# A change to a kernel

A Trainium2 kernel in Tile for eight cores. Each change is traced through the code before it is run; then its result is given, and at the end why.

## The inputs

From the reference program:

~~~python
D_MODEL = 1024
BATCH = 1
SEQ = 1024
DEPTH = 1
POOL_WINDOWS = (2, 4, 8, 16)
POOL_GROUPS = len(POOL_WINDOWS)
POOL_GROUP_DIM = D_MODEL // 8
POOL_WIDTH = POOL_GROUPS * POOL_GROUP_DIM
SGU_CHUNK = 128
SGU_HEADS = 8
SGU_WIDTH = D_MODEL
SGU_HEAD_DIM = SGU_WIDTH // SGU_HEADS
N_BRANCHES = 2
IN_WIDTH = POOL_WIDTH + 2 * SGU_WIDTH + N_BRANCHES * D_MODEL
SPLITS = (POOL_WIDTH,
          POOL_WIDTH + SGU_WIDTH,
          POOL_WIDTH + 2 * SGU_WIDTH,
          POOL_WIDTH + 2 * SGU_WIDTH + D_MODEL)
N_EXPERTS = 16
CAPACITY_FACTOR = 2
D_EXPERT = 2 * D_MODEL
ALPHA = (2 * DEPTH) ** 0.25
BETA = (8 * DEPTH) ** -0.25
LN_EPS = 1e-5
kernel_name = "hybrid_pool_sgu_ec_moe_deepnorm"
_drawn_inputs = setup_float32
def setup_float32(seed: int = 0) -> dict:
    key = jax.random.key(0)
    ks = jax.random.split(key, 24)
    def nrm(k, shape, scale):
        return jax.random.normal(k, shape, jnp.float32) * scale
    L, D = DEPTH, D_MODEL
    return {
        "x": nrm(ks[0], (BATCH, SEQ, D), 1.0),
        "in_ln_g": 1.0 + nrm(ks[1], (D,), 0.01),
        "in_ln_b": nrm(ks[2], (D,), 0.01),
        "w_in": nrm(ks[3], (L, D, IN_WIDTH), D ** -0.5),
        "b_in": nrm(ks[4], (L, IN_WIDTH), 0.01),
        "pool_w": nrm(ks[5], (L, POOL_GROUPS, POOL_GROUP_DIM, POOL_GROUP_DIM), POOL_GROUP_DIM ** -0.5),
        "pool_scale": 1.0 + nrm(ks[6], (L, POOL_WIDTH), 0.1),
        "sgu_ln_g": 1.0 + nrm(ks[7], (L, SGU_WIDTH), 0.01),
        "sgu_ln_b": nrm(ks[8], (L, SGU_WIDTH), 0.01),
        "sgu_w": nrm(ks[9], (L, SGU_HEADS, SGU_CHUNK, SGU_CHUNK), 0.5 * SGU_CHUNK ** -0.5),
        "sgu_b": 1.0 + nrm(ks[10], (L, SGU_HEADS, SGU_CHUNK), 0.1),
        "p_a": nrm(ks[11], (L, POOL_WIDTH, D), BETA * POOL_WIDTH ** -0.5),
        "p_b": nrm(ks[12], (L, SGU_WIDTH, D), BETA * SGU_WIDTH ** -0.5),
        "w_out": nrm(ks[13], (L, D, D), BETA * D ** -0.5),
        "ln1_g": 1.0 + nrm(ks[14], (L, D), 0.01),
        "ln1_b": nrm(ks[15], (L, D), 0.01),
        "w_router": nrm(ks[16], (L, D, N_EXPERTS), D ** -0.5),
        "w_gate": nrm(ks[17], (L, N_EXPERTS, D, D_EXPERT), D ** -0.5),
        "w_up": nrm(ks[18], (L, N_EXPERTS, D, D_EXPERT), D ** -0.5),
        "w_down": nrm(ks[19], (L, N_EXPERTS, D_EXPERT, D), BETA * D_EXPERT ** -0.5),
        "ln2_g": 1.0 + nrm(ks[20], (L, D), 0.01),
        "ln2_b": nrm(ks[21], (L, D), 0.01),
    }
def setup_float32(seed=0):
    import zlib
    import numpy as np
    out = dict(_drawn_inputs(seed))
    spreads = {}
    factors = {'in_ln_g': 4.703,
     'in_ln_b': 5.425,
     'b_in': 8.0,
     'pool_scale': 3.679,
     'sgu_ln_g': 8.0,
     'sgu_ln_b': 8.0,
     'sgu_b': 4.91,
     'ln1_g': 5.102,
     'ln1_b': 5.657,
     'ln2_g': 5.907,
     'ln2_b': 5.493}
    for name, (base, spread) in spreads.items():
        noise = np.random.default_rng([zlib.crc32(name.encode()), seed]).standard_normal(out[name].shape)
        drawn = base * np.exp(spread * noise) if base else spread * noise
        out[name] = __import__('jax').numpy.asarray(drawn.astype(out[name].dtype))
    for name, factor in factors.items():
        out[name] = (out[name] * factor).astype(out[name].dtype)
    return out
def setup_inputs():
    return {k: jnp.asarray(v).astype(jnp.bfloat16) for k, v in setup_float32(0).items()}
~~~

## The kernel

This version passes the check below. Parts that the changes do not touch are left out, as marked.

~~~python
from contextlib import ExitStack
import numpy as np
import ml_dtypes
import concourse.bass as bass
from concourse import mybir
from concourse.kernels.custom_comms.operand import DstId, remote_transfer
from concourse.libnrt import PhysicalAddress, get_dma_mask_from_physical, logical_to_physical_core_id
F32, BF16, F16 = mybir.dt.float32, mybir.dt.bfloat16, mybir.dt.float16
ALU = mybir.AluOpType
ACT = mybir.ActivationFunctionType
AX = mybir.AxisListType
ALPHA = 2.0 ** 0.25
EPS = 1e-5
GROUPS = [list(range(8))]
NRING = 10
NS = 52
ON_ACT, ON_DVE = (0, 1, 3, 5), (2, 4, 6)
def input_shard_spec():
    ax = ("core_a", "core_b", "hbm")
    return {
        "w_gate": (None, ax, None, None),
        "w_up": (None, ax, None, None),
        "w_down": (None, ax, None, None),
        "p_a": (None, None, "hbm"),
        "p_b": (None, None, "hbm"),
        "sgu_w": (None, "hbm", None, None),
        "sgu_b": (None, "hbm", None),
        "sgu_ln_g": (None, "hbm"),
        "sgu_ln_b": (None, "hbm"),
        "pool_w": (None, "hbm", None, None),
        "pool_scale": (None, "hbm"),
    }
def _tables():
# ... lines 34 to 51 left out
    for R in range(8):
        sel[:, 0, 518 + R] = sum(128 if q in ON_DVE else 64 for q in range(R)) + (448 - 64 * R if R in ON_ACT else 0)
    for c in range(8):
        for e in range(2):
# ... lines 56 to 70 left out
    bf = ml_dtypes.bfloat16
    return square, half, pool, sel.reshape(256, 526).astype(bf), cs.reshape(148, NS).astype(bf)
def kernel(tc, ins, outs):
    nc = tc.nc
    V, S, G, T = nc.vector, nc.scalar, nc.gpsimd, nc.tensor
# ... lines 76 to 84 left out
    with ExitStack() as ctx:
        cp = ctx.enter_context(tc.tile_pool(name="const", bufs=1))
        ring = ctx.enter_context(tc.tile_pool(name="ring", bufs=NRING))
        apool = ctx.enter_context(tc.tile_pool(name="act", bufs=1))
        class AP:
            def tile(self, shape, dt, name, tag=None):
                return apool.tile(shape, dt, name=name, tag=tag or name, bufs={"f4": 3, "c2": 8}.get(tag, 1))
        ap = AP()
        tp = ctx.enter_context(tc.tile_pool(name="tmp", bufs=2))
        pp = ctx.enter_context(tc.tile_pool(name="ps", bufs=8, space=bass.MemoryType.PSUM))
        def bank(shape=(128, 512), dt=F32):
            return pp.tile(list(shape), dt, name="bank", tag="bank")
        wz = cp.tile([128, 128], BF16, name="wz")
        V.memset(wz[:], 0.0)
        def warm(n):
            ps = bank((128, 4, 128))
            for i in range(n):
                T.matmul(ps[:], wz[:], wz[:].rearrange("p (o c) -> p o c", o=1).broadcast_to([128, 4, 128]), start=(i == 0), stop=(i == n - 1))
        warm(12)
        ld = nc.sync.dma_start
        xm = ap.tile([128, 2, 1024], BF16, name="xm", tag="f4")
        xh = ap.tile([32, 1024], BF16, name="xh", tag="c2")
# ... lines 107 to 109 left out
        hf = cp.tile([128, 128], F16, name="hf")
# ... lines 111 to 115 left out
        poolt = ap.tile([128, 1056], F16, name="poolt", tag="pa1")
        prow = ap.tile([1, 1056], F16, name="prow", tag="yb")
        ld(prow[:], pool_d[bass.ds(pid, 1), :])
        cst = cp.tile([74, NS], BF16, name="cst")
        ld(cst[:], cs_d[bass.ds(par * 74, 74), :])
        mhalf = cp.tile([128, 1], F32, name="mhalf")
        G.memset(mhalf[:], -0.5)
        ones16 = cp.tile([128, 128], F16, name="ones16")
        G.memset(ones16[:], 1.0)
        rows = cp.tile([74, 128], BF16, name="rows")
        r0 = 0
        for src in (ins["b_in"][0, :], ins["in_ln_g"][:], ins["in_ln_b"][:], ins["sgu_ln_g"][0, :],
                    ins["pool_scale"][0, :], ins["ln1_g"][0, :], ins["ln1_b"][0, :]):
# ... lines 129 to 131 left out
        sq = cp.tile([128, 256], BF16, name="sq")
        ld(sq[:], square_d[:, :])
        S.preload_act_table(ACT.Gelu_apprx_tanh)
        def kview(src):
            return src.rearrange("(k p) c -> p k c", p=128)
        def slot(dt=BF16):
            return ring.tile([128, 4096], dt, name="wchunk", tag="w")
        def v3(t, o, k, c):
            return t[:, o:o + k * c].rearrange("p (k c) -> p k c", k=k)
        def ldw(dst, src, step=1):
            for k in range(0, src.shape[1], step):
                ld(dst[:, k:k + step, :], src[:, k:k + step, :])
# ... lines 144 to 148 left out
        vbias = cp.tile([1, 512], BF16, name="vbias")
        ld(vbias[:], ins["b_in"][0:1, bass.ds(par * 512 + 1536, 512)])
        ldw(wv[:, 4:8], wvs[:, 4:8], 2)
        sgw = cp.tile([128, 4, 128], BF16, name="sgw")
# ... lines 153 to 156 left out
        sgb = cp.tile([1, 512], BF16, name="sgb")
        ld(sgb[:], ins["sgu_b"][0:1].rearrange("o h p -> o (h p)"))
        bcv = cp.tile([128, 512], BF16, name="bcv")
# ... lines 160 to 166 left out
        pw = cp.tile([128, 2, 128], BF16, name="pw")
        ld(pw[:], ins["pool_w"][0].rearrange("g c d -> c g d"))
        wr = cp.tile([128, 8, 16], BF16, name="wr")
# ... lines 170 to 183 left out
        selt = cp.tile([32, 526], BF16, name="selt")
        ld(selt[:], sel_d[bass.ds(pid * 32, 32), :])
        def cols(t, i):
            return t[:, 512 * i:512 * i + 512]
        srcs = []
        for e in range(2):
# ... lines 190 to 193 left out
        def slabs():
            for i, s_ in enumerate(srcs):
                src = kview(s_)
                dst = v3(slot(), 0, src.shape[1], src.shape[2])
                chunks.append(dst)
                step = (1 if i < 10 else 2) * src.shape[1] // 8
                for k in range(0, src.shape[1], step):
                    yield dst[:, k:k + step, :], src[:, k:k + step, :]
        gen = slabs()
        def pump(n, gate=None):
            for i in range(n):
                nxt = next(gen, None)
                if nxt is None:
                    return
                if i == 0 and gate is not None:
                    V.tensor_copy(nxt[0][:, 0, 0:1], gate)
                ld(*nxt)
        def prefetch(n=1):
            pump(4 * n)
        pump(8 * (NRING - 7))
        ident, iota_row = sq[:, 0:128], sq[:, 128:256]
        id16 = hf[:]
        ones_row = cp.tile([1, 128], BF16, name="ones_row")
        V.memset(ones_row[:], 1.0)
        big = cp.tile([128, 1920], BF16, name="big")
        wcol = cp.tile([128, 2], BF16, name="wcol")
        G.memset(wcol[:, 0:1], -0.5)
        G.memset(wcol[:, 1:2], -1.0)
        str_ = cp.tile([128, 2, 6], F32, name="vstat_r")
        aall = cp.tile([32, 8, 128], BF16, name="aall")
        rall = cp.tile([16, 8, 128], BF16, name="rall")
        hall = [cp.tile([128, 8, 512], F16, name="hall%d" % i) for i in range(2)]
        yall = [[cp.tile([128, 8, 512 // (e + 1)], BF16, name="yall%d%d" % (e, i)) for i in range(2 + e)] for e in range(2)]
        yall[1] += [cp.tile([128, 8, 128], BF16, name="yall1%d" % i) for i in (3, 4)]
        zr = yall[1][0][:, 0:4, :].bitcast(F16).rearrange("p a b -> p (a b)")
        yr = yall[1][1][:, 0:6, :].bitcast(F16).rearrange("p a b -> p (a b)").rearrange("p (j k t) -> p j k t", j=2, k=6)
        shared = [t[:] for t in (str_, aall, rall, *hall, *yall[0], *yall[1])]
        cc = ctx.enter_context(tc.collective(replica_groups=GROUPS, shared_outs=shared, sems=20))
        def pair_send(sem, moves):
            per = 16 // len(moves)
            for arm in tc.SwitchCoreId([mybir.EngineType.Pool], n=128):
                pa = PhysicalAddress.from_phys((int(arm) % 128) ^ 1)
                cc.remote_dma_fused([
                    remote_transfer(dst_ids=[DstId(rid=pa.rid, pnc=pa.pnc)],
                                    dma_engine_mask=((1 << per) - 1) << (per * i),
                                    remote_sem=sem.sem, src=s, dst=d) for i, (d, s) in enumerate(moves)])
        def all_send(sem, dst, src):
            return cc.remote_dma_broadcast_einops(dst[:], src[:], remote_sem=sem, repeat="R p f -> S p R f")
        for i in range(3):
            ps = bank((128, 352))
            T.matmul(ps[:], ones16[0:1, :], prow[:, 352 * i:352 * i + 352], start=True, stop=True)
            S.copy(poolt[:, 352 * i:352 * i + 352], ps[:])
        warm(5)
        pcol_ps = bank((128, NS))
        T.matmul(pcol_ps[:], rows[:], cst[:], start=True, stop=True)
        pcol = cp.tile([128, NS], F32, name="pcol")
        S.copy(pcol[:], pcol_ps[:])
        def add_eps(st, p, n, eps=EPS):
            V.tensor_scalar(st[0:p, 2:3], st[0:p, 2:3], n * eps, None, ALU.add)
        def rstd_of(mv, p):
            r = tp.tile([128, 1], F32, name="rstd")
            G.tensor_tensor(r[0:p], mv[0:p, 1:2], mhalf[0:p], ALU.pow)
            return r
        def ln_stats(x, p, gate=None):
            st = tp.tile([128, 2, 6], F32, name="bnst")
            for i in range(2):
                if gate is not None:
                    V.tensor_copy(st[0:p, i, 0:1], gate[i])
                V.bn_stats(st[0:p, i, :], x[0:p, 512 * i:512 * i + 512])
                if i == 0:
                    add_eps(st[:, 0, :], p, 1024)
            mv = tp.tile([128, 2], F32, name="mv", bufs=3)
            V.bn_aggr(mv[0:p], st[0:p].rearrange("p a b -> p (a b)"))
            return mv, rstd_of(mv, p)
        hT = ap.tile([128, 8, 288], F16, name="hT", tag="hx")
        xn = ap.tile([128, 2, 1024], F16, name="xn", tag="f4")
        xnh = ap.tile([32, 1024], F16, name="xnh", tag="c2")
        def norm_in(j, x, xo, n, gate=None):
            mv, rs = ln_stats(x, n, gate)
            V.tensor_scalar(xo, x, mv[0:n, 0:1], rs[0:n, 0:1], ALU.subtract, ALU.mult)
            for i in range(2):
                ps = bank((128, 4, n), F16)
                for k in range(4):
                    T.transpose(ps[:, k, :], xo[:, 512 * i + 128 * k:512 * i + 128 * k + 128], id16[0:n, 0:n])
                for kk in range(4):
                    k = 4 * i + kk
                    g, b, o = pcol[:, 14 + k:15 + k], pcol[:, 22 + k:23 + k], hT[:, k, 128 * j:128 * j + n]
                    if i == 0:
                        S.activation(o, ps[:, kk, :], ACT.Identity, bias=b, scale=g)
                    else:
                        V.tensor_scalar(o, ps[:, kk, :], g, b, ALU.mult, ALU.add)
            return mv
        def proj_v(j):
            ps = bank()
            for k in range(8):
                T.matmul(ps[:], hT[:, k, 128 * j:128 * j + 128], wv[:, k, :], start=(k == 0), stop=False)
            T.matmul(ps[:], ones_row[:], vbias[:], start=False, stop=True)
            S.activation(gv[:, j, :], ps[:], ACT.Gelu_apprx_tanh)
            V.bn_stats(vst[:, j, :], gv[:, j, :])
            add_eps(vst[:, j, :], 128, 512)
        gv = ap.tile([128, 2, 512], F32, name="gv", tag="f4")
        vst = ap.tile([128, 2, 6], F32, name="vst")
# ... lines 296 to 298 left out
        wsT = ap.tile([128, 4, 128], BF16, name="wsT")
        ps = bank((128, 4, 128), BF16)
        for j in range(4):
            T.transpose(ps[:, j, :], sgw[:, j, :], ident)
        S.copy(wsT[:].rearrange("q h (x i) -> q i h x", i=4), ps[:].rearrange("q i (h x) -> q i h x", h=4))
        proj_v(1)
        norm_in(2, xh[:], xnh[:], 32, [xn[0:32, 1, 0:1], xn[0:32, 1, 1:2]])
        G.tensor_scalar(pcol[:, 30:36], pcol[:, 30:36], 0.5 / ALPHA, None, ALU.mult)
        pump(9)
        pair_send(cc.sems[0], [(str_[:, 1 - j, :], vst[:, j, :]) for j in range(2)])
        aT = ap.tile([128, 2, 2, 144], F32, name="aT")
        edge = poolt[:, 1024:1056].rearrange("p (j e) -> p j e", j=2)
        for g in range(2):
# ... lines 312 to 314 left out
            b = pcol[:, g:g + 1]
            S.activation(aT[:, g, :, 8:136], ps[:, 0:256].rearrange("p (j t) -> p j t", j=2), ACT.Identity, bias=b)
            halo = ps[:, 256:288].rearrange("p (j t) -> p j t", j=2)
            V.scalar_tensor_tensor(aT[:, g, :, 0:8], halo[:, :, 0:8], b, edge[:, :, 0:8], ALU.add, ALU.mult)
            V.scalar_tensor_tensor(aT[:, g, :, 136:144], halo[:, :, 8:16], b, edge[:, :, 8:16], ALU.add, ALU.mult)
        C = ap.tile([128, 4, 128], F32, name="C", tag="c2")
        ps = bank((128, 4, 128))
# ... lines 322 to 324 left out
        S.mul(C[:], ps[:], 0.5 / ALPHA)
        def projT(dst, w, func, bias, scale=1.0):
            for j in range(4):
                ps = bank((128, 256))
                for k in range(8):
                    T.matmul(ps[:], w[:, k, 128 * j:128 * j + 128], hT[:, k, 0:256], start=(k == 0), stop=(k == 7))
                S.activation(dst[:, j, :], ps[:], func, bias=bias[:, j:j + 1], scale=scale)
        uT = ap.tile([128, 4, 256], F16, name="uT", tag="c2")
        projT(uT, wu, ACT.Gelu_apprx_tanh, pcol[:, 2:6])
        ta = ap.tile([128, 4, 256], F16, name="ta", tag="c2")
        tb = ap.tile([128, 4, 256], F16, name="tb", tag="c2")
# ... lines 336 to 339 left out
        G.affine_select(big[:, 896:1024], big[:, 896:1024], pattern=[[1, 128]], compare_op=ALU.is_ge, fill=-1e-37, base=0, channel_multiplier=-1)
        cc.wait_inc(cc.sems[0], 16, acquire=[str_[:]])
        vn = ap.tile([128, 2, 512], F16, name="vn", tag="c2")
        for j in range(2):
            sa = tp.tile([128, 2, 6], F32, name="vsa")
            V.tensor_copy(sa[:, 0, :], vst[:, j, :])
            V.tensor_copy(sa[:, 1, :], str_[:, j, :])
            mv = tp.tile([128, 2], F32, name="mv", bufs=3)
# ... lines 348 to 350 left out
        y = ap.tile([128, 2, 6, 128], F16, name="y", tag="yb")
        wins = poolt[:, 0:1024].rearrange("p (s j t) -> p s j t", s=4, j=2)
        pa = ap.tile([128, 2, 2, 128], F16, name="pa")
        for g in range(2):
            E = G if g == 0 else V
            sc = ap.tile([128, 3, 2, 144], F32, name="psum%d" % g, tag="f4")
# ... lines 357 to 367 left out
        for j in range(2):
# ... lines 369 to 371 left out
            mt = tp.tile([128, 4, 128], F16, name="mt")
# ... lines 373 to 375 left out
        ps = bank((128, 2, 2, 128))
# ... lines 377 to 381 left out
        slot_col = cp.tile([128, 1], F32, name="slot_col")
        iota_ps = bank((128, 128), BF16)
        T.transpose(iota_ps[:], iota_row, ident)
        V.tensor_copy(slot_col[:], iota_ps[:, 0:1])
        projT(tb, wgb, ACT.Tanh, pcol[:, 10:14], 0.5)
        wexp = ap.tile([128, 1], F32, name="wexp")
        S.activation(wexp[:], tb[:, 3, 255:256], ACT.Exp)
        mg = ap.tile([128, 2, 4, 128], F16, name="mg", tag="c2")
        mps = [bank((128, 2, 2, 128)) for c in range(4)]
        for c in range(4):
# ... lines 392 to 394 left out
            for k in range(4):
                T.matmul(mps[c][:, 1], wpb[:, k, cs], y[:, :, k, :], start=False, stop=False)
        cc.wait_inc(cc.sems[1], 16, acquire=[yall[1][1][:]])
        zp = [bank(), bank()]
        zs = ap.tile([128, 1024], F16, name="zs", tag="c2")
        def send_part(c):
            for i in range(2):
                T.matmul(zp[i][:], mg[:, 1, c, :], wo[:, c, 512 * i:512 * i + 512], start=(c == 0), stop=(c == 3))
        for c in range(4):
# ... lines 404 to 408 left out
            t1 = tp.tile([128, 2, 128], F32, name="t1", tag="th")
            t2 = tp.tile([128, 2, 128], F32, name="t2", tag="sg")
# ... lines 411 to 417 left out
        send_part(3)
        S.copy(zs[:, 0:512], zp[0][:])
        V.tensor_copy(zs[:, 512:1024], zp[1][:])
        pair_send(cc.sems[2], [(zr, zs[:])])
        lrow = [tp.tile([1, 1024], BF16, name="lrow", tag="th"), tp.tile([1, 1024], BF16, name="lrow", tag="sg")]
        for t, nm in zip(lrow, ("ln2_g", "ln2_b")):
            ld(t[:], ins[nm][0:1, :])
        pump(8 * 6 - 9, zs[:, 1023:1024])
        wrg = ap.tile([128, 8, 16], F16, name="wrg")
        lb = ap.tile([128, 8, 128], F16, name="lb", tag="c2")
# ... lines 428 to 431 left out
        for i in range(2):
            for k in range(4):
                T.matmul(z[i][:], mg[:, 0, k, :], wo[:, k, 512 * i:512 * i + 512], start=(k == 0), stop=False)
            for k in range(4):
                T.matmul(z[i][:, 128 * k:128 * k + 128], hT[:, 4 * i + k, 0:128], id16, start=False, stop=False)
        pump(8)
        cps = bank((128, 32))
# ... lines 439 to 442 left out
        csc = ap.tile([128, 32], F32, name="csc")
        S.copy(csc[:], cps[:])
        cc.wait_inc(cc.sems[2], 16, acquire=[yall[1][0][:]])
        zst = ap.tile([128, 2, 6], F32, name="zst")
        zc = ap.tile([128, 1024], F16, name="zc", tag="c2")
        for i in range(2):
            T.matmul(z[i][:], id16, zr[:, 512 * i:512 * i + 512], start=False, stop=True)
        warm(2)
        V.bn_stats(zst[:, 0, :], z[0][:])
        add_eps(zst[:, 0, :], 128, 1024, EPS / ALPHA ** 2)
        S.copy(zc[:, 512:1024], z[1][:])
        S.copy(zc[:, 0:512], z[0][:])
        V.bn_stats(zst[:, 1, :], z[1][:])
        zT = ap.tile([128, 8, 128], F16, name="zT", tag="c2")
        for i in (1, 0):
            ps = bank((128, 4, 128), F16)
            for k in range(4):
                T.transpose(ps[:, k, :], zc[:, 512 * i + 128 * k:512 * i + 128 * k + 128], id16)
            S.copy(zT[:, 4 * i:4 * i + 4, :], ps[:])
        warm(2)
        mv = tp.tile([128, 2], F32, name="mv", bufs=3)
        V.bn_aggr(mv[:], zst[:].rearrange("p a b -> p (a b)"))
        rs = rstd_of(mv, 128)
        nb = ap.tile([128, 1], F32, name="nb")
        V.scalar_tensor_tensor(nb[:], mv[:, 0:1], -1.0, rs[:], ALU.mult, ALU.mult)
        nrm = ap.tile([128, 1024], F16, name="nrm", tag="c2")
        lt = ap.tile([128, 16], F32, name="lt")
        V.scalar_tensor_tensor(lt[:], csc[:, 0:16], nb[:], csc[:, 16:32], ALU.mult, ALU.add)
        lps = bank((128, 16))
        for k in range(8):
            T.matmul(lps[:], zT[:, k, :], wrg[:, k, :], start=(k == 0), stop=(k == 7))
        warm(4)
        def row_bc(row, i):
            ps = bank()
            T.matmul(ps[:], ones_row[:], row[:, 512 * i:512 * i + 512], start=True, stop=True)
            return ps
        bcp = [row_bc(lrow[0], i) for i in range(2)]
        lg = ap.tile([128, 16], F32, name="lg")
        V.scalar_tensor_tensor(lg[:], lps[:], rs[:], lt[:], ALU.mult, ALU.add)
        S.activation(nrm[:, 0:512], z[0][:], ACT.Identity, bias=nb[:], scale=rs[:])
        nmax = ap.tile([128, 1], F32, name="nmax")
        V.tensor_reduce(nmax[:], lg[:], AX.X, ALU.max, negate=True)
        ex = ap.tile([128, 16], F32, name="ex")
        es = ap.tile([128, 1], F32, name="es")
        S.activation(ex[:], lg[:], ACT.Exp, bias=nmax[:], accum_out=es[:])
        nbx = ap.tile([128, 1], F32, name="nbx")
        G.tensor_scalar(nbx[:], es[:], 0.0, nb[:], ALU.mult, ALU.add)
        S.activation(nrm[:, 512:1024], z[1][:], ACT.Identity, bias=nbx[:], scale=rs[:])
        nT = ap.tile([128, 8, 128], F16, name="nT", tag="c2")
        for i in range(2):
            ps = bank((128, 4, 128), F16)
            for k in range(4):
                T.transpose(ps[:, k, :], nrm[:, 512 * i + 128 * k:512 * i + 128 * k + 128], id16)
            S.copy(nT[:, 4 * i:4 * i + 4, :], ps[:])
        er = ap.tile([128, 1], F32, name="er")
        V.reciprocal(er[:], es[:])
        aff = ap.tile([128, 16], F32, name="aff")
        V.tensor_scalar(aff[:], ex[:], er[:], 1e-30, ALU.mult, ALU.max)
        a12 = ap.tile([128, 32], BF16, name="a12")
        V.tensor_scalar(a12[:, 0:16], ex[:], er[:], 1e-30, ALU.mult, ALU.max)
        res = ap.tile([128, 16], F32, name="res")
        V.scalar_tensor_tensor(res[:], a12[:, 0:16], 128.0, aff[:], ALU.mult, ALU.add)
        V.scalar_tensor_tensor(a12[:, 16:32], a12[:, 0:16], -129.0, res[:], ALU.mult, ALU.add)
        ps = bank((32, 128), BF16)
        T.transpose(ps[:], a12[:], ident)
        arow = ap.tile([32, 128], BF16, name="arow")
        V.tensor_copy(arow[:], ps[:])
        i0 = all_send(cc.sems[3], aall, arow)
        i1 = [all_send(cc.sems[(4, 16)[i]], hall[i], nrm[:, 512 * i:512 * i + 512]) for i in range(2)]
        bcp += [row_bc(lrow[1], i) for i in range(2)]
        warm(5)
        bc2 = {}
        for j, nm in enumerate(("ln2_g", "ln2_b")):
            bc2[nm] = ap.tile([128, 1024], BF16, name="bc_" + nm, tag="c2")
            S.copy(bc2[nm][:, 0:512], bcp[2 * j][:])
            V.tensor_copy(bc2[nm][:, 512:1024], bcp[2 * j + 1][:])
        cc.wait_inc(cc.sems[3], i0, acquire=[aall[:]])
        aflat = aall[:].rearrange("p a b -> p (a b)")
        P = ap.tile([128, 2, 8, 128], F16, name="P", tag="f4")
        rank = [ap.tile([128, 8], F32, name="rank%d" % e) for e in range(2)]
        nacol = ap.tile([128, 8, 2], F32, name="nacol")
        acol_ps = bank((128, 8, 6))
        signs = [ap.tile([128, 2, 8], F32, name="signs%d" % e) for e in range(2)]
        diag = [ap.tile([128, 8], F32, name="diag%d" % e) for e in range(2)]
# ... lines 527 to 529 left out
        abc1 = ap.tile([128, 1024], F32, name="abc1", tag="pa1")
        def ranks1(c):
            R, Q = (6, 7, 5, 4)[c], c
            for h, lo, hi, sc in ((0, 0, 128 * R, 1.0 + 2.0 ** -18), (1, 128 * R + 128, 1024, 1.0 - 2.0 ** -18)):
                if hi > lo:
                    cmp = tp.tile([128, 896], BF16, name="cmpa")
                    S.activation(cmp[:, 0:hi - lo], abc1[:, lo:hi], ACT.Sign, bias=nacol[:, R, 1:2], scale=sc,
                                 accum_out=signs[1][:, h, R:R + 1])
            for q, lo, hi in ((R, R, R + 1), (Q, 0, 8)):
                cmp = tp.tile([128, 1024], BF16, name="cmpd")
                V.scalar_tensor_tensor(cmp[:, 0:128 * (hi - lo)], abc1[:, 128 * lo:128 * hi], nacol[:, q, 1:2],
                                       big[:, 896 - 128 * (q - lo):][:, 0:128 * (hi - lo)], ALU.add, ALU.is_gt,
                                       accum_out=(diag[1] if q == R else rank[1])[:, q:q + 1])
            V.tensor_scalar(P[:, 1, Q, :], iota_row, rank[1][:, Q:Q + 1], None, ALU.is_equal)
            if c == 3:
                sm = ap.tile([128, 4], F32, name="sm")
                V.tensor_tensor(sm[:], signs[1][:, 0, 4:8], signs[1][:, 1, 4:8], ALU.add)
                V.tensor_scalar(sm[:], sm[:], 0.5, 448.0, ALU.mult, ALU.add)
                V.tensor_tensor(rank[1][:, 4:8], sm[:], diag[1][:, 4:8], ALU.add)
                for R in range(4, 8):
                    V.tensor_scalar(P[:, 1, R, :], iota_row, rank[1][:, R:R + 1], None, ALU.is_equal)
        def ranks(e):
            abc = ap.tile([128, 1024], F32, name="abc0", tag="hx")
            for i in range(2):
                ps = bank()
                T.matmul(ps[:], selt[:, 128 * e:128 * e + 128], aflat[:, 512 * i:512 * i + 512], start=True, stop=True)
                if i == 0:
                    S.copy(abc[:, 0:512], ps[:])
                else:
                    V.tensor_copy(abc[:, 512:1024], ps[:])
            if e == 0:
                for R in range(8):
                    T.matmul(acol_ps[:, R, :], aall[:, R, :], selt[:, 256:262], start=True, stop=True)
                S.copy(nacol[:], acol_ps[:, :, 4:6])
                aps = [bank(), bank()]
                for i in range(2):
                    T.matmul(aps[i][:], selt[:, 128:256], aflat[:, 512 * i:512 * i + 512], start=True, stop=True)
                warm(4)
            sg, dg = signs[e], diag[e]
            cnt = [bank((128, 8)), bank((128, 8))]
            for i, (lo, hi) in enumerate(((0, 3), (3, 8))):
                T.matmul(cnt[i][:, lo:hi], ones_row[:], selt[0:1, 518 + lo:518 + hi], start=True, stop=False)
            def beaten(R, cmp):
                for J in range(R + 1, 8):
                    T.matmul(cnt[J >= 3][:, J:J + 1], cmp[:, 128 * (J - R - 1):128 * (J - R)], wcol[:, (R in ON_DVE) * 1:(R in ON_DVE) + 1],
                             start=False, stop=(R, J) in ((1, 2), (6, 7)))
                warm(2 - (R > 2))
            def on_dve(R, n):
                cmp = tp.tile([128, 1024], BF16, name="cmpd")
                V.scalar_tensor_tensor(cmp[:, 0:n], abc[:, 128 * R:128 * R + n], nacol[:, R, e:e + 1], big[:, 896:896 + n],
                                       ALU.add, ALU.is_gt, accum_out=dg[:, R:R + 1])
                return cmp[:, 128:]
            def on_act(R):
                cmp = tp.tile([128, 896], BF16, name="cmpa")
                S.activation(cmp[:, 0:896 - 128 * R], abc[:, 128 * R + 128:1024], ACT.Sign, bias=nacol[:, R, e:e + 1],
                             scale=1.0 - 2.0 ** -18, accum_out=sg[:, 0, R:R + 1])
                return cmp
            def finish(lo, hi):
                rk = rank[e][:, lo:hi]
                V.scalar_tensor_tensor(rk, sg[:, 0, lo:hi], 0.5, cnt[lo >= 3][:, lo:hi], ALU.mult, ALU.add)
                V.tensor_tensor(rk, rk, dg[:, lo:hi], ALU.add)
                for R in range(lo, hi):
                    V.tensor_scalar(P[:, e, R, :], iota_row, rank[e][:, R:R + 1], None, ALU.is_equal)
            a0, d2 = on_act(0), on_dve(2, 768)
            on_dve(0, 128)
            on_dve(1, 128)
            beaten(0, a0)
            a1 = on_act(1)
            beaten(1, a1)
            beaten(2, d2)
            d4, a3 = on_dve(4, 512), on_act(3)
            finish(0, 3)
            beaten(3, a3)
            beaten(4, d4)
            a5 = on_act(5)
            on_dve(3, 128)
            on_dve(5, 128)
            beaten(5, a5)
            d6 = on_dve(6, 256)
            on_dve(7, 128)
            beaten(6, d6)
            finish(3, 8)
            return aps
        def gather(e):
            pe = [bank((128, 4, 128)), bank((128, 4, 128))]
            for lo, hi in ((0, 3), (3, 8)):
                for i in range(2):
                    if e == 0 and lo == 0:
                        cc.wait_inc(cc.sems[(4, 16)[i]], i1[i], acquire=[hall[i][:]])
                    for R in range(lo, hi):
                        for k in range(4):
                            T.matmul(pe[i][:, k, :], hall[i][:, R, 128 * k:128 * k + 128], P[:, e, R, :],
                                     start=(R + k == 0), stop=(R == 7 and k == 3))
            xeT = ap.tile([128, 8, 128], F16, name="xeT%d" % e, tag="c2")
            for k in range(8):
                g, b = pcol[:, 36 + k:37 + k], pcol[:, 44 + k:45 + k]
                if k < 4:
                    S.activation(xeT[:, k, :], pe[0][:, k, :], ACT.Identity, bias=b, scale=g)
                else:
                    V.tensor_scalar(xeT[:, k, :], pe[1][:, k - 4, :], g, b, ALU.mult, ALU.add)
            return xeT
        rkc = ap.tile([128, 8, 2], BF16, name="rkc")
        rrow = ap.tile([16, 128], BF16, name="rrow")
        PT = ap.tile([128, 2, 8, 128], BF16, name="PT", tag="f4")
        h1T = ap.tile([128, 8, 128], F16, name="h1T", tag="c2")
        def rank_send():
            for e in range(2):
                V.tensor_scalar(rkc[:, :, e], rank[e][:], 200.0, None, ALU.min)
            ps = bank((16, 128), BF16)
            T.transpose(ps[:], rkc[:].rearrange("p a b -> p (a b)"), ident)
            V.tensor_copy(rrow[:], ps[:])
            cc.wait_inc(cc.sems[5], all_send(cc.sems[5], rall, rrow), acquire=[rall[:]])
        def build_pt():
            for k in range(8):
                G.tensor_scalar(h1T[:, k, :], nT[:, k, :], pcol[:, 36 + k:37 + k], pcol[:, 44 + k:45 + k], ALU.mult, ALU.add)
            for e in range(2):
                for i in range(2):
                    ps = bank()
                    T.matmul(ps[:], selt[0:16, 262 + 128 * e:390 + 128 * e],
                             rall[:].rearrange("p a b -> p (a b)")[:, 512 * i:512 * i + 512], start=True, stop=True)
                    V.tensor_scalar(PT[:, e, 4 * i:4 * i + 4, :], ps[:].rearrange("p (a b) -> p a b", a=4), slot_col[:],
                                    None, ALU.is_equal)
        z2 = []
        pieces = [(0, 256), (256, 512), (512, 768), (768, 896), (896, 1024)]
        def combine0(q):
            if q != 1:
                z2.append(bank())
            o, (lo, hi) = z2q(q), pieces[q]
            for R in range(8):
                T.matmul(o, PT[:, 0, R, :], yall[0][lo // 512][:, R, lo % 512:lo % 512 + hi - lo],
                         start=(R == 0 and q != 1), stop=False)
            for k in range(lo // 128, hi // 128):
                T.matmul(o[:, 128 * k - lo:128 * k - lo + 128], h1T[:, k, :], id16, start=False, stop=False)
        def combine1(q):
            for R in range(8):
                T.matmul(z2q(q), PT[:, 1, R, :], yall[1][q][:, R, :], start=False, stop=(R == 7 and q > 0))
        def z2q(q):
            return z2[max(q - 1, 0)][:, 256 if q == 1 else 0:][:, 0:pieces[q][1] - pieces[q][0]]
        def y_send(sem, dst, src):
            cc.wait_inc(cc.sems[sem], all_send(cc.sems[sem], dst, src), acquire=[dst[:]])
        for e in range(2):
            if e == 0:
                aps = ranks(0)
                xe = [gather(0), None]
                V.tensor_copy(abc1[:, 511:513], xe[0][:, 7, 0:2])
                S.copy(abc1[:, 0:512], aps[0][:])
                V.tensor_copy(abc1[:, 512:1024], aps[1][:])
                ahl = ap.tile([128, 8, 2, 2], BF16, name="ahl")
                V.tensor_copy(ahl[:].rearrange("p r e s -> p r (e s)"), acol_ps[:, :, 0:4])
            xeT = xe[e]
            gps = bank((128, 2))
            for R in range(8):
                T.matmul(gps[:], P[:, e, R, :], ahl[:, R, e, :], start=(R == 0), stop=(R == 7))
            gsb = ap.tile([128, 2], F32, name="gsb%d" % e)
            S.mul(gsb[:], gps[:], 0.5 / ALPHA)
            gate = ap.tile([128, 1], F32, name="gate%d" % e)
            G.tensor_tensor(gate[:], gsb[:, 0:1], gsb[:, 1:2], ALU.add)
            c0 = 12 * e
            hid = ap.tile([128, 16, 128], BF16, name="hid%d" % e, tag="f4")
            for c in range(4):
                pg, pu = bank(), bank()
                for (w, p) in ((chunks[c0 + 2 * c], pg), (chunks[c0 + 2 * c + 1], pu)):
                    if c == 0 and p is pg:
                        for k in range(8):
                            for j in range(4):
                                T.matmul(p[:, 128 * j:128 * j + 128], w[:, k, 128 * j:128 * j + 128], xeT[:, k, :],
                                         start=(k + j == 0), stop=(k == 7 and j == 3))
                        continue
                    for j in range(4):
# ... lines 699 to 701 left out
                th = tp.tile([128, 512], F32, name="th", tag="th")
                S.activation(th[:], pg[:], ACT.Tanh, scale=0.5)
                sg = tp.tile([128, 512], F32, name="sg", tag="sg")
                V.scalar_tensor_tensor(sg[:], th[:], 1.0, pg[:], ALU.add, ALU.mult)
                V.tensor_tensor(hid[:, 4 * c:4 * c + 4, :].rearrange("p a b -> p (a b)"), sg[:], pu[:], ALU.mult)
                prefetch(2)
                if e == 0:
                    ranks1(c)
                if e == 1 and c == 0:
                    build_pt()
            if e == 1:
                for q in range(5):
                    combine0(q)
            ye = ap.tile([128, 1024], BF16, name="ye%d" % e, tag="c2")
            for q, (lo, hi) in enumerate(pieces if e else [(256 * i, 256 * i + 256) for i in range(4)]):
                py = bank((128, hi - lo))
                w = chunks[c0 + 8 + lo // 256][:, :, lo % 256:lo % 256 + hi - lo]
                for f in range(16):
                    T.matmul(py[:], hid[:, f, :], w[:, f, :], start=(f == 0), stop=(f == 15))
                if q % 2 == 0:
                    V.tensor_scalar(ye[:, lo:hi], py[:], gate[:], None, ALU.mult)
                else:
                    S.activation(ye[:, lo:hi], py[:], ACT.Copy, scale=gate[:])
                if e == 1:
                    y_send((12, 13, 14, 15, 17)[q], yall[1][q], ye[:, lo:hi])
                elif q == 0:
                    rank_send()
                elif q % 2:
                    y_send(6 + q // 2, yall[0][q // 2], ye[:, 256 * q - 256:256 * q + 256])
            prefetch(4)
            if e == 0:
                xe[1] = gather(1)
        z2st = ap.tile([128, 5, 6], F32, name="z2st")
# ... lines 735 to 737 left out
                V.bn_stats(z2st[:, i, :], z2q(i))
                if i == 0:
                    add_eps(z2st[:, 0, :], 128, 1024, EPS / ALPHA ** 2)
        mv = tp.tile([128, 2], F32, name="mv", bufs=3)
        V.bn_aggr(mv[:], z2st[:].rearrange("p a b -> p (a b)"))
        rs = rstd_of(mv, 128)
        ob = ap.tile([128, 1024], BF16, name="ob", tag="c2")
        on = tp.tile([128, 512], F32, name="on", tag="th")
        om = tp.tile([128, 512], F32, name="om", tag="sg")
        oall = [t[:].bitcast(BF16) for t in hall]
        nm = ap.tile([128, 1], F32, name="nm")
        V.tensor_scalar(nm[:], mv[:, 0:1], -1.0, None, ALU.mult)
        V.scalar_tensor_tensor(om[:], z2[0][:], mv[:, 0:1], bc2["ln2_g"][:, 0:512], ALU.subtract, ALU.mult)
        for q in (2, 3, 4):
            lo, hi = pieces[q]
            S.activation(on[:, lo - 512:hi - 512], z2q(q), ACT.Identity, bias=nm[:])
        for i in range(2):
            cs = slice(256 * i, 256 * i + 256)
            V.scalar_tensor_tensor(ob[:, cs], om[:, cs], rs[:, 0:1], bc2["ln2_b"][:, cs], ALU.mult, ALU.add)
        V.tensor_tensor(on[:], on[:], bc2["ln2_g"][:, 512:1024], ALU.mult)
        V.scalar_tensor_tensor(ob[:, 512:1024], on[:], rs[:, 0:1], bc2["ln2_b"][:, 512:1024], ALU.mult, ALU.add)
        parts = [(0, 0, 256, (8, 9)), (0, 256, 512, (18, 19)), (1, 512, 1024, (10, 11))]
        for arm in tc.SwitchCoreId([mybir.EngineType.Pool], n=256):
# ... lines 761 to 763 left out
            pa = PhysicalAddress.from_phys(t)
            for i, lo, hi, sem in parts if r else ():
                cc.remote_dma_fused([
                    remote_transfer(dst_ids=[DstId(rid=pa.rid, pnc=pa.pnc)], dma_engine_mask=m,
                                    remote_sem=cc.sems[sem[r // 4]].sem, src=ob[:, lo:hi],
                                    dst=oall[i][:, r, lo - 512 * i:hi - 512 * i])])
        for arm in tc.SwitchCoreId([mybir.EngineType.Pool, mybir.EngineType.SP], n=256):
            if arm.logical % 8 == 0:
                for i in range(2):
                    ld(outs[0][0, 0:128, 512 * i:512 * i + 512], ob[:, 512 * i:512 * i + 512])
                for i, lo, hi, sem in parts:
                    o = oall[i][:, :, lo - 512 * i:hi - 512 * i]
                    for f in range(2):
                        a = (1, 4)[f]
                        cc.wait_inc(cc.sems[sem[f]], (48, 32)[f], acquire=[o[:, a:4 * f + 4, :]])
                        ld(outs[0][0, 128 * a:512 * f + 512, lo:hi].rearrange("(r p) d -> p r d", p=128), o[:, a:4 * f + 4, :])
~~~

## The check

Each version is built for the chip and then run in the instruction-level simulator with its race detector on. The run must end, and the outputs must be finite and agree with the reference within bounds. A version can fail by a data race, a semaphore race, a deadlock, NaN or inf, wrong values, a read of memory that it has not written, or a refusal by the build. The simulator fills memory that was never written with NaN and refuses most reads of bytes that still belong to an earlier tile. Tile gives a tile its slot at its first write; tiles of one tag take their slots in the order in which the code first writes them, while other ready work may be reordered; a deadlock over slots is found when the kernel is built.

## Change 1, to the kernel above

~~~diff
--- before.py
+++ after.py
@@ -14,7 +14,7 @@
 GROUPS = [list(range(8))]
 NRING = 10
 NS = 52
-ON_ACT, ON_DVE = (0, 1, 3, 5), (2, 4, 6)
+ON_ACT, ON_DVE = (0, 1, 3, 5, 6), (2, 4)
 def input_shard_spec():
     ax = ("core_a", "core_b", "hbm")
     return {
@@ -222,7 +222,7 @@
         str_ = cp.tile([128, 2, 6], F32, name="vstat_r")
         aall = cp.tile([32, 8, 128], BF16, name="aall")
         rall = cp.tile([16, 8, 128], BF16, name="rall")
-        hall = [cp.tile([128, 8, 512], F16, name="hall%d" % i) for i in range(2)]
+        hall = [cp.tile([128, 8, n], F16, name="hall%d" % n) for n in (384, 640)]
         yall = [[cp.tile([128, 8, 512 // (e + 1)], BF16, name="yall%d%d" % (e, i)) for i in range(2 + e)] for e in range(2)]
         yall[1] += [cp.tile([128, 8, 128], BF16, name="yall1%d" % i) for i in (3, 4)]
         zr = yall[1][0][:, 0:4, :].bitcast(F16).rearrange("p a b -> p (a b)")
@@ -471,15 +471,17 @@
         lps = bank((128, 16))
         for k in range(8):
             T.matmul(lps[:], zT[:, k, :], wrg[:, k, :], start=(k == 0), stop=(k == 7))
-        warm(4)
+        warm(6)
         def row_bc(row, i):
             ps = bank()
             T.matmul(ps[:], ones_row[:], row[:, 512 * i:512 * i + 512], start=True, stop=True)
             return ps
-        bcp = [row_bc(lrow[0], i) for i in range(2)]
         lg = ap.tile([128, 16], F32, name="lg")
         V.scalar_tensor_tensor(lg[:], lps[:], rs[:], lt[:], ALU.mult, ALU.add)
-        S.activation(nrm[:, 0:512], z[0][:], ACT.Identity, bias=nb[:], scale=rs[:])
+        S.activation(nrm[:, 0:384], z[0][:, 0:384], ACT.Identity, bias=nb[:], scale=rs[:])
+        def hall_send(i):
+            return all_send(cc.sems[(4, 16)[i]], hall[i], nrm[:, (0, 384)[i]:(384, 1024)[i]])
+        i1 = [hall_send(0)]
         nmax = ap.tile([128, 1], F32, name="nmax")
         V.tensor_reduce(nmax[:], lg[:], AX.X, ALU.max, negate=True)
         ex = ap.tile([128, 16], F32, name="ex")
@@ -487,13 +489,8 @@
         S.activation(ex[:], lg[:], ACT.Exp, bias=nmax[:], accum_out=es[:])
         nbx = ap.tile([128, 1], F32, name="nbx")
         G.tensor_scalar(nbx[:], es[:], 0.0, nb[:], ALU.mult, ALU.add)
+        S.activation(nrm[:, 384:512], z[0][:, 384:512], ACT.Identity, bias=nbx[:], scale=rs[:])
         S.activation(nrm[:, 512:1024], z[1][:], ACT.Identity, bias=nbx[:], scale=rs[:])
-        nT = ap.tile([128, 8, 128], F16, name="nT", tag="c2")
-        for i in range(2):
-            ps = bank((128, 4, 128), F16)
-            for k in range(4):
-                T.transpose(ps[:, k, :], nrm[:, 512 * i + 128 * k:512 * i + 128 * k + 128], id16)
-            S.copy(nT[:, 4 * i:4 * i + 4, :], ps[:])
         er = ap.tile([128, 1], F32, name="er")
         V.reciprocal(er[:], es[:])
         aff = ap.tile([128, 16], F32, name="aff")
@@ -508,9 +505,15 @@
         arow = ap.tile([32, 128], BF16, name="arow")
         V.tensor_copy(arow[:], ps[:])
         i0 = all_send(cc.sems[3], aall, arow)
-        i1 = [all_send(cc.sems[(4, 16)[i]], hall[i], nrm[:, 512 * i:512 * i + 512]) for i in range(2)]
-        bcp += [row_bc(lrow[1], i) for i in range(2)]
-        warm(5)
+        i1.append(hall_send(1))
+        bcp = [row_bc(lrow[j], i) for j in range(2) for i in range(2)]
+        nT = ap.tile([128, 8, 128], F16, name="nT", tag="c2")
+        for i in range(2):
+            ps = bank((128, 4, 128), F16)
+            for k in range(4):
+                T.transpose(ps[:, k, :], nrm[:, 512 * i + 128 * k:512 * i + 128 * k + 128], id16)
+            S.copy(nT[:, 4 * i:4 * i + 4, :], ps[:])
+        warm(3)
         bc2 = {}
         for j, nm in enumerate(("ln2_g", "ln2_b")):
             bc2[nm] = ap.tile([128, 1024], BF16, name="bc_" + nm, tag="c2")
@@ -573,7 +576,7 @@
                 for J in range(R + 1, 8):
                     T.matmul(cnt[J >= 3][:, J:J + 1], cmp[:, 128 * (J - R - 1):128 * (J - R)], wcol[:, (R in ON_DVE) * 1:(R in ON_DVE) + 1],
                              start=False, stop=(R, J) in ((1, 2), (6, 7)))
-                warm(2 - (R > 2))
+                warm((2, 2, 1, 1, 0, 0, 0)[R])
             def on_dve(R, n):
                 cmp = tp.tile([128, 1024], BF16, name="cmpd")
                 V.scalar_tensor_tensor(cmp[:, 0:n], abc[:, 128 * R:128 * R + n], nacol[:, R, e:e + 1], big[:, 896:896 + n],
@@ -589,7 +592,7 @@
                 V.scalar_tensor_tensor(rk, sg[:, 0, lo:hi], 0.5, cnt[lo >= 3][:, lo:hi], ALU.mult, ALU.add)
                 V.tensor_tensor(rk, rk, dg[:, lo:hi], ALU.add)
                 for R in range(lo, hi):
-                    V.tensor_scalar(P[:, e, R, :], iota_row, rank[e][:, R:R + 1], None, ALU.is_equal)
+                    (G if R == 2 else V).tensor_scalar(P[:, e, R, :], iota_row, rank[e][:, R:R + 1], None, ALU.is_equal)
             a0, d2 = on_act(0), on_dve(2, 768)
             on_dve(0, 128)
             on_dve(1, 128)
@@ -602,24 +605,36 @@
             beaten(3, a3)
             beaten(4, d4)
             a5 = on_act(5)
-            on_dve(3, 128)
-            on_dve(5, 128)
             beaten(5, a5)
-            d6 = on_dve(6, 256)
-            on_dve(7, 128)
-            beaten(6, d6)
+            gather_part(0, 0, 3)
+            for R in (3, 5, 6, 7):
+                on_dve(R, 128)
+            beaten(6, on_act(6))
             finish(3, 8)
+            gather_part(1, 0, 3)
+            for i in range(2):
+                gather_part(i, 3, 8)
             return aps
+        def gatherer(e):
+            pe = [bank((128, 4, 128)), bank((128, 4, 128))]
+            def part(i, lo, hi):
+                if e == 0 and i + lo == 0:
+                    for j in range(2):
+                        cc.wait_inc(cc.sems[(4, 16)[j]], i1[j], acquire=[hall[j][:]])
+                for R in range(lo, hi):
+                    for k in range(4 * i, 4 * i + 4):
+                        h = hall[k > 2]
+                        kk = k - 3 * (k > 2)
+                        T.matmul(pe[i][:, k % 4, :], h[:, R, 128 * kk:128 * kk + 128], P[:, e, R, :],
+                                 start=(R + k % 4 == 0), stop=(R == 7 and k % 4 == 3))
+            return pe, part
         def gather(e):
-            pe = [bank((128, 4, 128)), bank((128, 4, 128))]
-            for lo, hi in ((0, 3), (3, 8)):
+            if e:
+                pe, part = gatherer(1)
                 for i in range(2):
-                    if e == 0 and lo == 0:
-                        cc.wait_inc(cc.sems[(4, 16)[i]], i1[i], acquire=[hall[i][:]])
-                    for R in range(lo, hi):
-                        for k in range(4):
-                            T.matmul(pe[i][:, k, :], hall[i][:, R, 128 * k:128 * k + 128], P[:, e, R, :],
-                                     start=(R + k == 0), stop=(R == 7 and k == 3))
+                    part(i, 0, 8)
+            else:
+                pe = pe0
             xeT = ap.tile([128, 8, 128], F16, name="xeT%d" % e, tag="c2")
             for k in range(8):
                 g, b = pcol[:, 36 + k:37 + k], pcol[:, 44 + k:45 + k]
@@ -669,6 +684,7 @@
             cc.wait_inc(cc.sems[sem], all_send(cc.sems[sem], dst, src), acquire=[dst[:]])
         for e in range(2):
             if e == 0:
+                pe0, gather_part = gatherer(0)
                 aps = ranks(0)
                 xe = [gather(0), None]
                 V.tensor_copy(abc1[:, 511:513], xe[0][:, 7, 0:2])
@@ -744,7 +760,7 @@
         ob = ap.tile([128, 1024], BF16, name="ob", tag="c2")
         on = tp.tile([128, 512], F32, name="on", tag="th")
         om = tp.tile([128, 512], F32, name="om", tag="sg")
-        oall = [t[:].bitcast(BF16) for t in hall]
+        oall = [t[:] for t in yall[0]]
         nm = ap.tile([128, 1], F32, name="nm")
         V.tensor_scalar(nm[:], mv[:, 0:1], -1.0, None, ALU.mult)
         V.scalar_tensor_tensor(om[:], z2[0][:], mv[:, 0:1], bc2["ln2_g"][:, 0:512], ALU.subtract, ALU.mult)
~~~

### Trace

1. The diff, hunk by hunk.
 - `ON_ACT`/`ON_DVE`: row 6 moves to ACT; touches the `sel` table and `wcol` choice.
 - `hall`: two F16 tiles of 384 and 640 columns replace two of 512.
 - Softmax part: `nrm[:, 0:384]` is sent early on semaphore 4, and `nrm[:, 384:512]` is written after `nbx`.
 - Sends: `nT` and all four `bcp` banks follow the sends; the second part goes on semaphore 16.
 - `beaten`: `warm((2, 2, 1, 1, 0, 0, 0)[R])`.
 - `finish`: `P[:, e, 2, :]` moves to GpSimd.
 - `ranks`/`gatherer`: gather matmuls enter `ranks`; banks `pe0`.
 - `oall` becomes `yall[0]`.

2. Does the rank arithmetic still hold with row 6 on ACT? Rank is `0.5*sg + cnt + dg`. For R=6, `on_act(6)` takes `abc[:, 896:1024]`, 128 columns into `cmp[:, 0:128]`; the sign sum S gives a count 0.5S + 64, and the table adds 448 - 384 = 64. For J=7, `beaten(6, ...)` uses `wcol` column 0, -0.5, and the table's sum over q=6 is now 64: 64 - 0.5·sum. Diagonal: `on_dve(6, 128)` now accumulates only the diagonal block, where the old 256 columns also held block 7. Nothing is counted twice.

3. Are the constants exact in bf16? R=0: 448; 1: 64+384=448; 2: 128; 3: 256+256=512; 4: 320; 5: 448+128=576; 6: 512+64=576; 7: 576. Each is a multiple of 64 with a short significand, hence exact. The remaining lines of `_tables` are left out.

4. Are all columns of `sg` written before `finish(3, 8)`? Columns 3, 5, 6 come from `accum_out`. Columns 4 and 7 had no ACT write in the passing code either, and were read there; their fill must lie in left-out lines 527 to 529. The diff adds a write and needs no new fill.

5. Could the new `hall` be indexed wrongly? k=0..2 take `hall[0]` at 0, 128, 256, ending at 384. k=3 gives kk=0, k=7 gives kk=4, ending at 640. Senders write `nrm[:, 0:384]` and `nrm[:, 384:1024]`. Width is 8·1024 F16 in total, unchanged. The first gather trip, `i + lo == 0`, waits for both semaphores before any read, including k=3 of bank 0, which needs `hall[1]`.

6. Is `nrm` complete before each send? The first send reads only 0:384, written by the activation just above. The rest is written by two activations before `i1.append(hall_send(1))`. The later write to 384:512 is disjoint from the first send's source.

7. PSUM flags: `start=(R + k % 4 == 0)` fires for k=0 on `pe[0]` and k=4 on `pe[1]`, each the first matmul in its bank. The Trainium skill's PSUM page states that the first flag clears the bank's bits and later unflagged writes overwrite clear columns. So R=0, k=1..3 overwrite, and R=1..7 add; R=2 and R=3 remain in that order. `cnt` matmuls between them use other banks.

8. Do eight banks suffice? Live at `gather_part(0, 0, 3)`: `acol_ps`, two `aps`, `cnt[1]`, possibly `cnt[0]`, `pe0[0]`: 6. `pe0[1]` makes 7 at most, leaving one for warm banks. `warm(0)` makes a tile that is never written; a slot is given at the first write, so it takes none. Earlier, four `bcp` and two `nT` banks, six of the eight, are drained by S and V copies, while `z` drains through `nbx`, which needs no `bcp`. No cycle forms.

9. SBUF tags: first writes in `c2` remain nrm, nT, two bc2, xeT0, and `P` keeps its place in `f4`. `cmpa` order is rows 0, 1, 3, 5, 6, each freed by its `beaten`. `cmpd` diagonal results have no later reader.

10. Is the GpSimd compare legal? Its operands are `iota_row`, `rank[0][:, 2:3]` and `P`, all SBUF, so the PSUM ban is not touched. GpSimd already runs `tensor_scalar` with a pointer scalar. The Trainium skill does not say that `is_equal` is excluded. `P` is a tracked tile, so the matmul waits on Pool.

11. Can gather inside `ranks` stall for ever? PE waits for all cores' `hall` sends. Every core issues these before its ranks, and they do not depend on any gather. It closes.

12. Python scope: `pe0, gather_part = gatherer(0)` runs before `ranks(0)`; `gatherer` is defined earlier. For e=1 `gather` makes its own banks and runs `part(i, 0, 8)` without waits, after e=0 has acquired both.

13. `bcp` now is j0i0, j0i1, j1i0, j1i1, matching `bcp[2 * j]` and `bcp[2 * j + 1]`.

14. `oall` on `yall[0]`: could a peer's `ob` land in core 0 while core 0 still reads `yall[0]` in `combine0`? The peer's `ob` needs `mv`, hence `combine1` of all five pieces, hence core 0's last `y_send`. That needs core 0's py bank of q=4. In code all `combine0(q)` precede every py of e=1, and z2 banks, same tag, must be first written before these py banks. Their first matmul already needs `yall[0]` and `PT`, so a wait for arrival holds py back as well.

15. First matmul is not last matmul: could R=1..7 fall behind py? They are earlier in the code, on the same engine, and need only the already acquired `yall[0]` and the `PT` written at c=0. Scheduling freedom leaves a small doubt. Given that order, the skill's TensorE page has matmuls complete in program order, so the py(4) completion that releases `ye` covers the `combine0` reads.

16. Other writers of core 0's `yall[0]`, the sends on semaphores 6 and 7, were waited for in full before `combine0`, so the same chain orders them before `ob`. Shapes match: [128, 8, 512] BF16, so dropping the bitcast is right. Each part's final `wait_inc` acquires rows 1:4 and 4:8 before the store. Target selection, lines 761 to 763, is left out and unchanged.

17. No step ends in a failure. The riskiest new access is the remote write into `yall[0]`, closed by `combine0` standing before the down-projection whose `y_send` gates every peer. Remaining doubts are that ordering under rescheduling, the Pool compare, and the unwritten warm tiles. The forecast is a pass.

Verdict before the run: it passes the check (chance of passing: 77 in 100).

### Result

The version passed the check.

## Why change 1 passed

A near version failed with a data race:

~~~text
concourse.bass_interp.WorkerRaceCondition: Worker process crashed during simulation: 1 (exit code 1), 2 (exit code 1), 3 (exit code 1), 4 (exit code 1), 5 (exit code 1), 6 (exit code 1), 7 (exit code 1), 8 (exit code 1)
Worker 1 raised bass_rust.RaceCondition: Multi-core race on hall640_252: prior op issued by core 0, current op issued by core 0 (detected on core 0)
READ(hall640_252) without proper synchronization with prior op WRITE(hall640_252) that updates collective_16_88 to 2, but this READ only waited on collective_16_88 >= 0.
[cut]
~~~

From that version to this one:

~~~diff
--- before.py
+++ after.py
@@ -619,6 +619,6 @@
             pe = [bank((128, 4, 128)), bank((128, 4, 128))]
             def part(i, lo, hi):
-                if e == 0 and lo == 0:
-                    for j in range(i + 1):
+                if e == 0 and i + lo == 0:
+                    for j in range(2):
                         cc.wait_inc(cc.sems[(4, 16)[j]], i1[j], acquire=[hall[j][:]])
                 for R in range(lo, hi):
~~~

The weak place is the bank boundary in `gatherer`. The landing buffers are split at column 384, but a PSUM bank takes four 128-column blocks, so `h = hall[k > 2]` makes bank 0 (k = 0 to 3) read `hall[1]` at k = 3. The first call, `gather_part(0, 0, 3)`, therefore touches both buffers.

In this version `if e == 0 and i + lo == 0:` with `for j in range(2):` declares both counts before the first matmul. By default `cc.wait_inc` executes nothing; this core's later accesses to the buffers in `acquire=` wait for the count.

The near version used `for j in range(i + 1)`. At i = 0 that declares only `cc.sems[4]` for `hall[0]`; `hall[1]` is declared when i = 1, after the k = 3 reads are already in the program. Its message fits: a READ of `hall640_252` "only waited on collective_16_88 >= 0", against a WRITE that brings the semaphore to 2, one sender's step. The message names the buffer but not the matmul; the k = 3 blocks of the first trip are the only reads of `hall[1]` that the code places before its declaration.

The later calls `gather_part(1, 0, 3)` and `gather_part(i, 3, 8)` follow both declarations. The rule is how `cc.wait_inc` works; the pair of versions comes from the run.

The trace in hindsight. The forecast was right. Step 5 decided it: it saw that "k=3 of bank 0" needs `hall[1]` and that the first trip declares both semaphores before any read. Its word "waits" is not exact: the two calls only declare the counts, and each read waits for the count of its own buffer, so the k = 0 to 2 reads at R = 0 do not wait for the second semaphore. Step 17 ranked another access as riskiest, but the near version's fault was the one step 5 had closed. Its three remaining doubts are settled by the pass for the build and the simulator only; the chip is not run. Step 4 rested on left-out fill lines, step 3 partly on the left-out `_tables`, and step 14 took the peers' need of all `combine1` pieces although the lines that call it are left out.

To carry over. When a receive buffer is split at a column that differs from the PSUM bank boundary, list which buffer each block of the first gather trip reads, and check that every one is declared with `cc.wait_inc` before that read in the code.
